# A change to a kernel

A Trainium2 kernel in raw Bass. Each change is traced through the code before it is run; then its result is given, and at the end why.

## The inputs

From the reference program:

~~~python
D_MODEL = 1024
BATCH = 1
SEQ = 512
DEPTH = 1
D_MIX = 2 * D_MODEL
D_ATT = D_MIX // 2
ATT_HEAD_DIM = 64
ATT_HEADS = D_ATT // ATT_HEAD_DIM
ATT_STEPS = 128
DILATIONS = (1, 4, 16)
D_SSM = D_MIX - D_ATT
SSM_HEAD_DIM = 64
SSM_HEADS = D_SSM // SSM_HEAD_DIM
SSM_GROUPS = 2
SSM_STATE = 128
CONV_WIDTH = 4
CHUNK = 128
D_CONV = D_SSM + 2 * SSM_GROUPS * SSM_STATE
D_IN_PROJ = 4 * D_ATT + D_SSM + D_CONV + SSM_HEADS
SPLITS = (D_ATT, 2 * D_ATT, 3 * D_ATT, 4 * D_ATT, 4 * D_ATT + D_SSM, 4 * D_ATT + D_SSM + D_CONV)
NORM_EPS = 1e-5
N_MIXERS = 2
EPS = 1e-6
GDN_QK_HEADS = 8
GDN_V_HEADS = 16
GDN_HEAD_DIM = 128
GDN_CONV = 4
GDN_CHUNK = 64
GDN_QK_W = GDN_QK_HEADS * GDN_HEAD_DIM
GDN_V_W = GDN_V_HEADS * GDN_HEAD_DIM
GDN_CONV_W = 2 * GDN_QK_W + GDN_V_W
GDN_IN = GDN_CONV_W + GDN_V_W + 2 * GDN_V_HEADS
NSA_HEADS = 16
NSA_GROUPS = 4
NSA_HPG = NSA_HEADS // NSA_GROUPS
NSA_HEAD_DIM = 64
NSA_CMP_LEN = 32
NSA_CMP_STRIDE = 16
NSA_SLC_LEN = 64
NSA_TOP_K = 8
def setup_inputs(seed=0):
    out = dict(first_inputs(seed))
    for name, value in second_inputs(seed + 1).items():
        if name != "x":
            out[name + "_2"] = value
    return out
def setup_inputs(seed=0):
    import zlib
    import numpy as np
    out = dict(_drawn_inputs(seed))
    spreads = {}
    factors = {'conv_b': 3.586, 'ada_b_2': 5.19, 'gdn_norm_w_2': 3.151}
    for name, (base, spread) in spreads.items():
        noise = np.random.default_rng([zlib.crc32(name.encode()), seed]).standard_normal(out[name].shape)
        drawn = base * np.exp(spread * noise) if base else spread * noise
        out[name] = jnp.asarray(drawn.astype(out[name].dtype))
    for name, factor in factors.items():
        out[name] = (out[name] * factor).astype(out[name].dtype)
    return out
~~~

## The kernel

This version passes the check below. Parts that the changes do not touch are left out, as marked.

~~~python
from contextlib import ExitStack
import numpy as np
import concourse.bass as bass
from concourse import mybir
F32 = mybir.dt.float32
F32R = mybir.dt.float32r
ALU = mybir.AluOpType
ACT = mybir.ActivationFunctionType
P = 128
SEQ, D_MODEL = 512, 1024
TT = SEQ // P
KT = D_MODEL // P
HALF = KT // 2
COLS = 512
# ... lines 15 to 26 left out
QK_HEADS, V_HEADS = 8, 16
# ... lines 28 to 80 left out
    def wait(self, n=None):
# ... lines 82 to 182 left out
class WeightStream:
# ... lines 184 to 210 left out
    def channels(self, pe, n, par, banks, x_hi, x_lo, banks_free):
        pe.wait_ge(banks_free, n + 1)
        for s in range(2):
            self.wait_unit(pe, s, n)
            for e in range(4):
                for kk in range(HALF):
                    k = HALF * s + kk
                    cols = slice(e * P, (e + 1) * P)
                    mm = three_products(self.nc, banks[:, 4 * par + e, :], self.hi[s][:, kk, cols],
                                        self.lo[s][:, kk, cols], x_hi[:, k, :], x_lo[:, k, :], k == 0, k == KT - 1)
            mm.then_inc(self.units_used, 1)
    def tokens(self, pe, n, par, banks, x_hi, x_lo, banks_free):
        pe.wait_ge(banks_free, n + 1)
        for s in range(2):
            self.wait_unit(pe, s, n)
            for t in range(TT):
                for kk in range(HALF):
                    k = HALF * s + kk
                    rows = slice(t * P, (t + 1) * P)
                    mm = three_products(self.nc, banks[:, 4 * par + t, :], x_hi[:, k, rows], x_lo[:, k, rows],
                                        self.hi[s][:, kk, :], self.lo[s][:, kk, :], k == 0, k == KT - 1)
# ... lines 232 to 285 left out
def projections1(nc, a, ahead, split, raw, masks, small, cond, resid, qk, vals, tok, xbc, dt, adt, bias_in, pool_dmas):
    w_in = a["w_in"][0].rearrange("(k p) c -> p k c", p=P)
    xT = a["xT"].rearrange("(k p) t -> p k t", p=P)
    B_QK, B_V, B_X, B_Z = 4, 2, D_CONV1 // COLS, 4
# ... lines 290 to 292 left out
    with ctx:
# ... lines 294 to 330 left out
        def _(sp):
# ... lines 332 to 355 left out
            with nc.sync.Fori(0, B_Z) as j:
# ... lines 357 to 361 left out
        def _(act):
# ... lines 363 to 412 left out
            for j in range(B_Z):
                if j + 1 < B_Z:
# ... lines 415 to 429 left out
        def _(dve):
# ... lines 431 to 477 left out
            with nc.vector.Fori(N_Z + 1, N_Z + B_Z) as n:
# ... lines 479 to 481 left out
        def _(pe):
# ... lines 483 to 498 left out
            for part in (x_hi, x_lo):
                for e in range(4):
                    for kk in range(HALF):
                        nc.tensor.matmul(ps[:, e, :], w.hi[0][:, kk, e * P:(e + 1) * P], part[:, kk, :],
                                         start=part is x_hi and kk == 0, stop=False, skip_group_check=True)
            w.wait_unit(pe, 0, 0)
            for e in range(4):
                for kk in range(HALF):
                    mm = nc.tensor.matmul(ps[:, e, :], w.lo[0][:, kk, e * P:(e + 1) * P], x_hi[:, kk, :],
# ... lines 508 to 511 left out
            for e in range(4):
                for kk in range(HALF):
                    k = HALF + kk
                    cols = slice(e * P, (e + 1) * P)
                    mm = three_products(nc, ps[:, e, :], w.hi[1][:, kk, cols], w.lo[1][:, kk, cols],
# ... lines 517 to 530 left out
            with nc.tensor.Fori(0, B_Z // 2) as i:
# ... lines 532 to 705 left out
def scan_and_output(nc, a, ahead, wba, wba_in, mix_in, split, raw, att_f, m_g, masks, small, resid, row_f, tok, xbc, dt, adt, modc,
# ... lines 707 to 717 left out
    with ctx:
# ... lines 719 to 797 left out
        def _(pe):
# ... lines 799 to 847 left out
            def unit_tile(u, t, bank, first, last, lows=False):
                s, k0 = u % 2, OUT_UNITS[u][1]
                rows = slice(t * P, (t + 1) * P)
                for kk in range(HALF):
                    if lows:
                        pe.wait_ge(m_lo_ok, k0 + kk + 1)
                    k = slot_of(k0 + kk)
                    mm = three_products(nc, ps[:, bank, :], m_hi[:, k, rows], m_lo[:, k, rows],
                                        w.hi[s][:, kk, :], w.lo[s][:, kk, :], first and kk == 0, last and kk == HALF - 1)
# ... lines 857 to 1193 left out
def second_mixer(nc, a, ahead, wba, wba_in, split, raw, masks, resid, row_f, modc, gain, small, z):
# ... lines 1195 to 1197 left out
    B_CONV, B_Z, N_BA = D_CONV2 // COLS, D_Z2 // COLS, 2 * V_HEADS
    NB, HB = 2, 4
    ctx = Phase(nc, "mixer2")
    with ctx:
# ... lines 1202 to 1249 left out
            h_hi.parts.append(early.enter_context(nc.sbuf_tensor("mixer2_hb_hi", [P, HALF, SEQ], F32R)))
            h_lo.parts.append(early.enter_context(nc.sbuf_tensor("mixer2_hb_lo", [P, HALF, SEQ], F32R)))
        vr_all = sb("vr", [P, 2, 2, TT, P])
        R = sb("R", [P, 2, P])
        w_sb = sb("w_sb", [P, 2, P])
        we = sb("we", [P, 2, P])
        qt = sb("qt", [P, 2, P])
        S = sb("S", [P, 2, P])
        junk = sb("junk", [P, 2, P])
        xn = z[:, :, 0:D_MODEL]
        h = space[:, 0:KT * SEQ].rearrange("p (k t) -> p k t", t=SEQ)
        tiles_out = flat(ring[:]).rearrange("p (e t) -> p e t", t=SEQ)
        PT = ring
        C = resid[:].rearrange("p t (m c) -> p (t m) c", c=P)
        strict, block32 = masks2[:, 0, :], masks2[:, 1, :]
        space_u = space[:, 0:2048].rearrange("p (s m c) -> p s m c", s=2, c=P)
        space_t = space[:, 2048:2048 + 2 * 1056].rearrange("p (s x) -> p s x", s=2)
        U = [space_u[:, s] for s in range(2)]
        KQm = space_u[:, 0, 4:8]
        Cc = flat(space_u[:, 1]).rearrange("p (m c) -> p m c", c=32)
        T, V = (space_t[:, s, 0:1024].rearrange("p (m c) -> p m c", c=P) for s in range(2))
        Cf, Uf = space_t[:, 0], space_t[:, 1]
        steps, E = es[:, 0], es[:, 1]
        O = [flat(es[:, s]).rearrange("p (h c e) -> p h c e", h=2, c=TT) for s in range(2)]
        vr = [vr_all[:, s] for s in range(2)]
        vst = flat(raw[1][:])[:, 0:2 * SEQ].rearrange("p (h t) -> p h t", h=2)
        vr_first = flat(raw[1][:])[:, 2 * SEQ:].rearrange("p (h c e) -> p h c e", h=2, c=TT)
        m_hi, m_lo = h_hi, h_lo
        partial = z[:, :, 0:D_MODEL]
        gated = flat(es[:, 0])
        halves = sums[:, :, 0, :]
        row_g, row_b = flat(Uc[:]), flat(Tc[:])
        diag = space_t[:, 0, 0:D_MODEL]
# ... lines 1283 to 1289 stand in the diff
        xn_ok = sem("xn_ok")
        h_turned = sem("h_turned")
        high_ok = sem("high_ok")
        h_ok = sem("h_ok")
        low_ok = sem("low_ok")
        banks_free = sem("banks_free")
        cw_in = sem("cw_in")
        ba_split = sem("ba_split")
        ba_made = sem("ba_made")
        ba_out = sem("ba_out")
        zeroed = sem("zeroed")
        spilled = [sem(f"spilled{i}") for i in range(2)]
        conv = ConvStream(nc, sem, pre, acc, cw, ps, False)
        beta_step = sem("beta_step")
        g_ok = sem("g_ok")
        zp_made, zp_half, zp_out = sem("zp_made"), sem("zp_half"), sem("zp_out")
        consts_in = sem("consts_in")
        sums_ok, decays_ok = sem("sums_ok"), sem("decays_ok")
        own_s = sem("own_s")
        pool_s = sem("pool_s")
        sel_ok = sem("sel_ok")
        st_in = [sem(f"st_in{i}") for i in range(2)]
        turned = sem("turned")
        sq_ok = sem("sq_ok")
        tok_out = sem("tok_out")
        kk_made = sem("kk_made")
        kk_out = sem("kk_out")
        steps_ok = sem("steps_ok")
        seg_made = sem("seg_made")
        e_ok = sem("e_ok")
        c_ok = sem("c_ok")
        pt_ok = sem("pt_ok")
# ... lines 1322 to 1335 left out
        r_ok, qt_ok = sem("r_ok"), sem("qt_ok")
        w_made, w_ok, o_made, o_ok = (sem(n) for n in ("w_made", "w_ok", "o_made", "o_ok"))
        s_ok = sem("s_ok")
        osq_ok = sem("osq_ok")
        rs_ok = sem("rs_ok")
        heads_out = sem("heads_out")
        z_gated, z_ok = sem("z_gated"), sem("z_ok")
        m_g_in, row_g_in, x_in = sem("m_g_in"), sem("row_g_in"), sem("x_in")
        m_turned, m_hi_ok, m_lo_ok = sem("m_turned"), sem("m_hi_ok"), sem("m_lo_ok")
        wo_in = [sem(f"wo_in{r}") for r in range(2)]
        wo_hi = sem("wo_hi")
        wo_lo = [sem(f"wo_lo{s}") for s in range(3)]
        yp_half, yp_made, yp_out = sem("yp_half"), sem("yp_made"), sem("yp_out")
        b_used = sem("b_used")
        acc_made = sem("acc_made")
        gate_in, gate_made, gate_out = sem("gate_in"), sem("gate_made"), sem("gate_out")
        part_ok = sem("part_ok")
        added, sum_ok, factor_ok, last_ok = sem("added"), sem("sum_ok"), sem("factor_ok"), sem("last_ok")
        out_s = sem("out_s")
        S_COUNT = (0, 1, 3, 5)
        OUT_UNITS = ((0, 0, 0, 0), (1, 0, 4, 0), (0, 0, 0, 1), (1, 1, 4, 1),
                     (0, 0, 8, 0), (1, 0, 12, 0), (0, 0, 8, 1), (2, 1, 12, 1))
        OUT_HI = [w.hi[0], w.hi[1], w3[0]]
        OUT_LO = [w.lo[0], w.lo[1], w3[1]]
        block = ctx.enter_context(nc.Block())
        def out_count(v, place):
            return sum(OUT_UNITS[n][place] == OUT_UNITS[v][place] for n in range(v + 1))
        def out_rest(engine, queue, v):
            slot, r = OUT_UNITS[v][:2]
            queue.wait_ge(wo_hi, v + 1)
            engine.tensor_tensor(OUT_LO[slot][:], raw[r][:], OUT_HI[slot][:], ALU.subtract).then_inc(wo_lo[slot], 1)
# ... lines 1367 to 1373 stand in the diff
                for kind in ("V", "Z", "T"):
                    if kind == "T" and lv == 1:
                        continue
                    parts += [(kind, lv, grp) for grp in range(2)]
            return parts
        UP, LOW = slice(0, 64), slice(64, P)
        SLOTS = (1, 3, 4, 5, 7, 8, 9, 11, 12, 13)
        def part_at(j, n):
            return doubling_parts(j)[SLOTS.index(n)] if n in SLOTS else None
        def expand_group(engine, j, grp, compact, full, done):
            src = compact[:, 8 * j + 4 * grp:8 * j + 4 * grp + 4, :]
            engine.tensor_tensor(full[:, 4 * grp:4 * grp + 4, :].rearrange("p m (r c) -> p m r c", c=32),
                                 src.unsqueeze(2).broadcast_to([P, 4, 4, 32]),
                                 block32.rearrange("p (r c) -> p r c", c=32).unsqueeze(1).broadcast_to([P, 4, 4, 32]),
                                 ALU.mult).then_inc(done, 1)
        @block.sync
        def _(sp):
            def load(n):
                for s in range(2):
                    w.load(sp, s, n, w_in[:, HALF * s:HALF * (s + 1), n * COLS:(n + 1) * COLS])
            def spill(b):
                sp.wait_ge(conv.conv_done, 2 + 4 * (b + 1))
                sp.dma_start(kept[4 * b:4 * b + 4].rearrange("e p t -> p e t"),
                             tiles_out[:, 4 * (b % 2):4 * (b % 2) + 4, :]).then_inc(spilled[b % 2], 16)
            def stage(i, j):
                for x in range(2):
                    sp.dma_start(st[:, j % 2, x, :], kept[x * QK_HEADS + i * HB + j]).then_inc(st_in[j % 2], 16)
            def stage_v(i, j):
                tile = 2 * QK_HEADS + i * (2 * HB) + 2 * j
                sp.dma_start(vst, kept[tile:tile + 2].rearrange("e p t -> p e t")).then_inc(vst_in, 16)
            def load_out(v):
# ... lines 1405 to 1431 left out
            sp.wait_ge(w.lo_ready, 2 * (B_CONV + B_Z) + 2)
# ... lines 1433 to 1496 left out
        def _(pe):
# ... lines 1498 to 1509 left out
            for s in range(2):
                w.wait_unit(pe, s, 0)
                for e in range(4):
                    for kk in range(HALF):
                        k = HALF * s + kk
                        cols = slice(e * P, (e + 1) * P)
                        if e == 0:
                            if s == 0:
                                turn_x(4 + kk)
                            pe.wait_ge(low_ok, k + 1)
                        mm = three_products(nc, ps[:, e, :], w.hi[s][:, kk, cols], w.lo[s][:, kk, cols],
# ... lines 1521 to 1541 left out
            def z_triple(u, half, kk):
                n, t = divmod(u, TT)
                rows_t = slice(t * P, (t + 1) * P)
                if kk == 0:
                    if half == 0:
                        if 2 <= u < 8 or u >= 14:
                            pe.wait_ge(zp_out, u - 1 if u < 8 else u - 7)
                        elif u == 8:
                            pe.wait_ge(sq_ok, at(0, 8, HB - 1, 8))
                            pe.wait_ge(tok_out, at(0, 1, HB - 1, 1))
                        elif u == 10:
                            pe.wait_ge(kk_out, at(0, 2, HB - 1, 2))
                        elif u == 12:
                            pe.wait_ge(e_ok, at(0, 1, HB - 1, 1))
                    if t == 0:
                        w.wait_unit(pe, half, B_CONV + n)
                k = HALF * half + kk
                mm = three_products(nc, ps[:, Z_BANKS[u], :], h_hi[:, k, rows_t], h_lo[:, k, rows_t],
                                    w.hi[half][:, kk, :], w.lo[half][:, kk, :], k == 0, k == KT - 1)
                if kk == HALF - 1:
                    if half:
                        mm.then_inc(zp_made, 1)
                    elif t == TT - 1:
                        mm.then_inc(zp_half, 1)
            def z_unit(v, half):
                for kk in range(HALF):
                    z_triple(v, half, kk)
            def z_pair(u, half):
                for v in (u, u + 1):
                    z_unit(v, half)
# ... lines 1572 to 1604 left out
            def turn_v(i, j):
# ... lines 1606 to 1610 left out
                else:
                    pe.wait_ge(e_ok, at(1, 1, HB - 1, 1))
                    pe.wait_ge(yp_out, 6)
# ... lines 1614 to 1617 left out
            def double(i, j, kind, lv, grp):
                bank = psZ if kind == "Z" else psA
                q = 2 * lv + grp + 1
                if kind == "V":
                    if lv == 0:
                        pe.wait_ge(tx_ok, at(i, 2, j, grp + 1))
                        if j:
                            pe.wait_ge(v_out, at(i, 4, j - 1, 2 + grp + 1))
                    else:
                        pe.wait_ge(t_out, at(i, 2, j, q - 2))
                elif kind == "Z":
                    pe.wait_ge(v_out, at(i, 4, j, q))
                    if lv == 0:
                        pe.wait_ge(ux_ok, at(i, 2, j, grp + 1))
                        pe.wait_ge(vr_ok, at(i, 2, j, grp + 1))
# ... lines 1633 to 1636 left out
                for c in range(TT):
                    m = 4 * grp + c
                    out = bank[:, grp, c * P:(c + 1) * P]
                    if lv and kind == "V":
                        mm = nc.tensor.matmul(out[LOW, 0:64], C[UP, 8 * j + m, 64:P], T[UP, m, 0:64], start=True, stop=True)
                    elif lv:
                        mm = nc.tensor.matmul(out[UP, 64:P], V[LOW, m, 0:64], U[j % 2][LOW, m, 64:P], start=True, stop=True)
                    elif kind == "V":
                        mm = nc.tensor.matmul(out, C[:, 8 * j + m, :], T[:, m, :], start=True, stop=True)
                    elif kind == "Z":
# ... lines 1647 to 1649 left out
                mm.then_inc({"V": v_made, "Z": z_made, "T": t_made}[kind], 1)
# ... lines 1651 to 1674 left out
                if c < TT - 1:
                    pe.wait_ge(we_ok, at(i, 3, j, c + 1))
                    nc.tensor.matmul(flat(psK[:, 2:4, :]), ktok[:, j, c, :], flat(we[:]), start=True, stop=True)\
                        .then_inc(ds_made, 1)
                fill(4 * c + 2)
                pe.wait_ge(w_ok, at(i, 4, j, c + 1))
                if c:
                    pe.wait_ge(qt_ok, at(i, 6, j, 2 * c))
                elif j or i:
                    pe.wait_ge(o_ok, at(i, 4, j, 0))
                for h in range(2):
                    mm = nc.tensor.matmul(psO[:, 2 + h, :], PT[:, 8 * j + 4 * h + c, :], w_sb[:, h, :], start=True, stop=True)
                mm.then_inc(o_made, 1)
                fill(4 * c + 3)
            def turn_m(e, bank):
                pe.wait_ge(z_ok, 8 * (e // 2 + 1))
                for t in range(TT):
                    tr = nc.tensor.transpose(ps[:, bank, t * P:(t + 1) * P], z[:, t, e * P:(e + 1) * P], ident)
                tr.then_inc(m_turned, 1)
            def y_triple(v, half, kk):
                n, t = divmod(v, TT)
                rows_t = slice(t * P, (t + 1) * P)
                k = HALF * half + kk
                if kk == 0:
                    if half:
                        pe.wait_ge(m_lo_ok, 8)
                    elif v == 0:
                        pe.wait_ge(zp_out, TT * B_Z)
                    elif v == 2:
                        pe.wait_ge(sq_ok, at(1, 8, HB - 1, 8))
                        pe.wait_ge(tok_out, at(1, 1, HB - 1, 1))
# ... lines 1706 to 1712 stand in the diff
                    pe.wait_ge(m_lo_ok, kk + 1)
                mm = three_products(nc, ps[:, Y_BANKS[v], :], m_hi[:, k, rows_t], m_lo[:, k, rows_t],
                                    w.hi[half][:, kk, :], w.lo[half][:, kk, :], k == 0, k == KT - 1)
                if kk == HALF - 1:
                    if half:
                        mm.then_inc(yp_made, 1)
                    elif t == TT - 1:
                        mm.then_inc(yp_half, 1)
            def y_unit(v, half):
                for kk in range(HALF):
                    y_triple(v, half, kk)
            def y_pair(u, half):
                for v in (u, u + 1):
                    y_unit(v, half)
            def out_bank(half, t):
                return (2, 3, 4, 5, 6, 7, 0, 1)[TT * half + t]
            def out_triple(half, k, t):
                v = 4 + 2 * half + (k - 8) // HALF
                slot = OUT_UNITS[v][0]
                rows_t = slice(t * P, (t + 1) * P)
                return three_products(nc, ps[:, out_bank(half, t), :], m_hi[:, k - 8, rows_t], m_lo[:, k - 8, rows_t],
                                      OUT_HI[slot][:, k % HALF, :], OUT_LO[slot][:, k % HALF, :], k == 8, k == 15)
# ... lines 1735 to 1740 stand in the diff
            FIRST = [(8, 0), (9, 0), (10, 0), (8, 1), (9, 1), (11, 0), (10, 1), (11, 1)] +\
                    [(8 + n % HALF, n // HALF) for n in range(2 * HALF, TT * HALF)]
            def last_fill(n):
                if n < 2:
                    for e in (8 + 2 * n, 9 + 2 * n):
                        turn_m(e, e - 6)
                elif n in (2, 4):
                    gate_row(n // 2 - 1)
                if n == 5:
                    pe.wait_ge(wo_lo[0], 3)
                if n >= 5:
                    k, t = FIRST[n - 5]
                    pe.wait_ge(m_lo_ok, 9 + max(k - 8, t))
                    out_triple(0, k, t)
            z_pair(0, 0)
            z_pair(0, 1)
            z_unit(2, 0)
            build(0, 0)
            z_unit(3, 0)
            z_pair(2, 1)
            build(0, 1)
            z_pair(4, 0)
            build(0, 2)
            z_pair(4, 1)
# ... lines 1765 to 1773 stand in the diff
                    y_unit(1, 0)
                    build(1, 1)
                    build(1, 2)
                    pe.wait_ge(e_ok, at(1, 1, 2, 1))
                    turn_m(6, 4)
                    turn_m(7, 5)
                    build(1, 3)
# ... lines 1781 to 1800 stand in the diff
                        if parts:
                            if n == 0:
                                turn_v(i, j + 1)
                            if n in SLOTS:
                                double(i, j + 1, *part_at(j + 1, n))
                        elif i == 0:
                            if n < 2:
                                for e in (2 * n, 2 * n + 1):
                                    turn_m(e, 2 + e)
                            elif n in (5, 6, 7, 9):
                                y_triple(0, 0, (5, 6, 7, 9).index(n))
                            elif n == 10:
                                pe.wait_ge(m_lo_ok, 2)
                                turn_m(4, 2)
                                turn_m(5, 3)
                        else:
                            last_fill(n)
                    for c in range(TT):
                        chunk_products(i, j, c, fill)
            pe.wait_ge(gate_out, 2)
            for e in (12, 13):
                turn_m(e, 13 - e)
            for k, t in FIRST[11:]:
                mm = out_triple(0, k, t)
            mm.then_inc(b_used, 1)
            pe.wait_ge(wo_lo[1], 3)
            pe.wait_ge(m_lo_ok, 14)
            for t in range(TT):
                for k in (12, 13):
                    out_triple(0, k, t)
            for e in (14, 15):
                turn_m(e, 15 - e)
# ... lines 1833 to 1849 left out
        def _(act):
# ... lines 1851 to 1874 left out
            def evacuate_z(u):
                n, t = divmod(u, TT)
                act.wait_ge(zp_made, u + 1)
                nc.scalar.activation(z[:, t, n * COLS:(n + 1) * COLS], ps[:, Z_BANKS[u], :], ACT.Silu).then_inc(zp_out, 1)
            def round_z(n, half):
                act.wait_ge(w.landed[half], (B_CONV + n) * 16)
                if half:
                    act.wait_ge(zp_made, TT * n)
                else:
                    act.wait_ge(zp_half, n)
# ... lines 1885 to 1890 left out
            for b in range(B_CONV):
# ... lines 1892 to 1898 left out
                for pair in range(2):
                    last = b == B_CONV - 1
                    conv.read_and_silu(act, b, b % 2, pair, dst, banks_free, make_decays if last and pair == 0 else None)
                    if last:
                        evacuate_z(pair)
# ... lines 1904 to 1923 left out
            def evacuate(i, j, kind, lv, grp):
                q = 2 * lv + grp + 1
                ms4 = slice(4 * grp, 4 * grp + 4)
                src = psA[:, grp, :].rearrange("p (m c) -> p m c", c=P)
                if kind == "V":
# ... lines 1929 to 1937 left out
                elif kind == "T":
                    act.wait_ge(t_made, at(i, 2, j, q))
                    nc.scalar.activation(T[UP, ms4, 0:64], src[UP, :, 0:64], ACT.Copy).then_inc(t_out, 1)
# ... lines 1941 to 1951 left out
            def round_out(v, done, count):
                slot, r = OUT_UNITS[v][:2]
                act.wait_ge(wo_in[r], 16 * out_count(v, 1))
                act.wait_ge(done, count)
                nc.scalar.activation(OUT_HI[slot][:], raw[r][:], ACT.Copy).then_inc(wo_hi, 1)
            def evacuate_y(u):
                n, t = divmod(u, TT)
                act.wait_ge(yp_made, u + 1)
                nc.scalar.activation(partial[:, t, n * COLS:(n + 1) * COLS], ps[:, Y_BANKS[u], :], ACT.Copy).then_inc(yp_out, 1)
# ... lines 1961 to 1972 left out
                if c:
                    out_squares(i, j, c - 1)
                elif j:
                    out_squares(i, j - 1, TT - 1)
                fill(4 * c + 2)
                fill(4 * c + 3)
            squares(0, 0)
            exps(0, 0)
            round_z(1, 0)
            evacuate_z(2)
            evacuate_z(3)
            round_z(1, 1)
            squares(0, 1)
            compact(0, 0)
            exps(0, 1)
            squares(0, 2)
            compact(0, 1)
            exps(0, 2)
            evacuate_z(4)
            evacuate_z(5)
            round_z(2, 0)
            squares(0, 3)
            compact(0, 2)
            exps(0, 3)
            round_z(2, 1)
            compact(0, 3)
            evacuate_z(6)
            evacuate_z(7)
            evacuate_z(8)
            evacuate_z(9)
            round_z(3, 0)
# ... lines 2004 to 2012 stand in the diff
                    squares(1, 0)
                    act.wait_ge(z_gated, HB)
                    exps(1, 0)
                    squares(1, 1)
                    compact(1, 0)
                    exps(1, 1)
                    squares(1, 2)
                    compact(1, 1)
                    exps(1, 2)
                    for e in (6, 7):
                        high(e, e - 2)
                    squares(1, 3)
                    compact(1, 2)
                    exps(1, 3)
                    compact(1, 3)
                    evacuate_y(0)
                    evacuate_y(1)
                    round_out(2, yp_half, 1)
                    evacuate_y(2)
                    evacuate_y(3)
                    round_out(3, yp_made, TT)
                    evacuate_y(4)
# ... lines 2035 to 2044 stand in the diff
                        if parts:
                            if n in SLOTS:
                                evacuate(i, j + 1, *part_at(j + 1, n))
                            if j == 0 and n == 15:
                                if i == 0:
                                    round_out(1, zp_made, TT * B_Z)
                                else:
                                    round_out(5, yp_made, 2 * TT)
                        elif n in (1, 2, 3):
                            if i == 0 and n == 1:
                                act.wait_ge(m_g_in, 16)
                            for e in ((0, 1), (2,), (3,))[n - 1]:
                                high(8 * i + e, 2 + e)
                            if i and n == 3:
                                gate_out_half(0)
                        elif i == 0 and n == 11:
                            for e in (4, 5):
                                high(e, e - 2)
                        elif i and n == 5:
                            gate_out_half(1)
                    for c in range(TT):
                        chunk_part(i, j, c, fill)
                out_squares(i, HB - 1, TT - 1)
            act.wait_ge(heads_out, NB)
            for e in (12, 13):
                high(e, 13 - e)
            round_out(6, b_used, 1)
            round_out(7, o_made, NB * HB * TT)
            for e in (14, 15):
                high(e, 15 - e)
            for half_n in range(2):
# ... lines 2076 to 2084 left out
        def _(pool):
# ... lines 2086 to 2094 left out
            def expand(i, j, compact, full, done):
                for grp in range(2):
                    if done is tx_ok:
                        pool.wait_ge(v_made, at(i, 4, j - 1, 2 + grp + 1))
                    expand_group(nc.gpsimd, j, grp, compact, full, done)
# ... lines 2100 to 2106 left out
            def heads_z(i, j):
                return z[:, :, (i * HB + j) * 2 * P:(i * HB + j + 1) * 2 * P].rearrange("p c (h e) -> p h c e", h=2)
            def gate_heads(i, j):
                pool.wait_ge(o_ok, at(i, 4, j, 4))
                if i == 0 and j == 0:
                    pool.wait_ge(zp_out, TT * B_Z)
                nc.gpsimd.tensor_tensor(heads_z(i, j), heads_z(i, j), O[j % 2], ALU.mult).then_inc(z_gated, 1)
            def finish(i, j):
                pool.wait_ge(rs_ok, at(i, 1, j, 1))
                pool.wait_ge(z_gated, at(i, 1, j, 1))
                nc.gpsimd.tensor_tensor(heads_z(i, j), heads_z(i, j),
                                        rs[:, j % 2].unsqueeze(3).broadcast_to([P, 2, TT, P]), ALU.mult).then_inc(z_ok, 8)
            def add_partial(t):
                if t:
                    pool.wait_ge(part_ok, 2 * t)
                nc.gpsimd.tensor_tensor(gated, partial[:, t, :], row_b, ALU.mult).then_inc(part_ok, 1)
                pool.wait_ge(part_ok, 2 * t + 1)
                nc.gpsimd.tensor_tensor(resid[:, t, :], resid[:, t, :], gated, ALU.add).then_inc(part_ok, 1)
            def begin(i):
                if i:
                    pool.wait_ge(z_ok, 8 * (HB - 1))
                    pool.wait_ge(z_made, at(0, 4, HB - 1, 4))
                pool.wait_ge(sel_ok, i * 3 + 1)
                log_decay_steps(i, 0)
                nc.gpsimd.memset(Uf, 0.0).then_inc(eye_ok, 1)
                pool.wait_ge(eye_ok, i * 2 + 1)
                nc.gpsimd.memset(Uf.rearrange("p (a b) -> p a b", b=33)[:, :, 0], 1.0).then_inc(eye_ok, 1)
            begin(0)
            for i in range(NB):
                for j in range(HB):
                    if j + 1 < HB:
# ... lines 2138 to 2143 stand in the diff
                pool.wait_ge(uc_ok, i * 2 + 2)
                expand(i, 1, Tc, T, tx_ok)
                expand(i, 1, Uc, U[1], ux_ok)
                out_rest(nc.gpsimd, pool, 4 * i)
                for j in range(HB):
                    if j:
                        gate_heads(i, j - 1)
                        norm_factor(i, j - 1)
                        finish(i, j - 1)
                    if j + 2 < HB:
                        expand(i, j + 2, Tc, T, tx_ok)
                        pool.wait_ge(w_made, at(i, 4, j, 4))
                        expand(i, j + 2, Uc, U[j % 2], ux_ok)
                    if j == 1:
                        out_rest(nc.gpsimd, pool, 4 * i + 1)
                if i == 0:
                    begin(1)
                else:
                    pool.wait_ge(gate_out, 2)
                    pool.wait_ge(x_in, 16)
                    pool.wait_ge(yp_out, 2 * TT)
                    pool.wait_ge(z_ok, 8 * (NB * HB - 1))
                    for t in range(3):
                        add_partial(t)
                gate_heads(i, HB - 1)
                norm_factor(i, HB - 1)
                finish(i, HB - 1)
            add_partial(3)
            out_rest(nc.gpsimd, pool, 7)
            for t in range(TT):
                pool.wait_ge(sum_ok, t + 1)
# ... lines 2175 to 2184 left out
        def _(dve):
# ... lines 2186 to 2277 left out
            def invert_32(i, beside):
                dve.wait_ge(cc_ok, at(i, 4, HB - 1, 4))
                own.did(nc.vector.transpose(Cf[:, 0:1024].rearrange("p (c s) -> p c s", s=32),
                                            Cc.rearrange("p m c -> p c m")))
                dve.wait_ge(eye_ok, i * 2 + 2)
                cd, ud = (f[:, 0:1024].rearrange("p (c s) -> p c s", s=32) for f in (Cf, Uf))
                for s in range(31):
                    if s in beside:
                        beside[s]()
                    later, rows_s = slice(s + 1, 32), s + 1
                    shape = [P, 31 - s, rows_s]
                    t = tmp[:, 0:(31 - s) * rows_s].rearrange("p (c r) -> p c r", r=rows_s)
                    own.wait()
                    own.did(nc.vector.tensor_tensor(t, cd[:, later, s:s + 1].broadcast_to(shape),
                                                    ud[:, s:s + 1, 0:rows_s].broadcast_to(shape), ALU.mult))
                    own.wait()
                    own.did(nc.vector.tensor_tensor(ud[:, later, 0:rows_s], ud[:, later, 0:rows_s], t, ALU.add))
                own.wait()
                blocks = Uf[:, 0:1024].rearrange("p (c s) -> p c s", s=32)
                nc.vector.transpose(Uc[:].rearrange("p m c -> p c m"), blocks).then_inc(uc_ok, 1)
                nc.vector.transpose(Tc[:].rearrange("p m s -> p s m"), blocks.rearrange("p c s -> p s c")).then_inc(uc_ok, 1)
                dve.wait_ge(uc_ok, i * 2 + 2)
                for grp in range(2):
                    expand_group(nc.vector, 0, grp, Tc, T, tx_ok)
            def doubled(i, j, kind, lv, grp):
                if kind == "V" and lv == 0:
                    dve.wait_ge(vt_made, at(i, 1, j, 1))
                    dve.wait_ge(rinv_ok, i + 1)
                    nc.vector.tensor_tensor(values_of(i, j)[:, grp], psZ[:, grp, :].rearrange("p (c e) -> p c e", e=P),
                                            rinv[:, j, :].unsqueeze(2).broadcast_to([P, TT, P]), ALU.mult).then_inc(vr_ok, 1)
                elif kind == "Z":
                    dve.wait_ge(z_made, at(i, 4, j, 2 * lv + grp + 1))
                    if lv:
                        nc.vector.tensor_copy(U[j % 2][UP, 4 * grp:4 * grp + 4, 64:P],
                                              psZ[UP, grp, :].rearrange("p (m c) -> p m c", c=P)[:, :, 64:P]).then_inc(u_ok2, 1)
                        return
                    level = masks2[:, 2, :].bitcast(mybir.dt.int32)
                    nc.vector.copy_predicated(U[j % 2][:, 4 * grp:4 * grp + 4, :], level.unsqueeze(1).broadcast_to([P, 4, P]),
                                              psZ[:, grp, :].rearrange("p (m c) -> p m c", c=P)).then_inc(u_ok2, 1)
# ... lines 2317 to 2342 left out
                        for h in range(2):
                            nc.vector.scalar_tensor_tensor(out=S[:, h, :], in0=S[:, h, :],
                                                           scalar=dsel[:, 2, 2 * j + h, c:c + 1], in1=psK[:, 2 + h, :],
                                                           op0=ALU.mult, op1=ALU.add).then_inc(s_ok, 1)
                    else:
                        nc.vector.tensor_copy(S[:], psK[:, 2:4, :]).then_inc(s_ok, 1)
                fill(4 * c + 2)
                dve.wait_ge(o_made, at(i, 4, j, c + 1))
                out = O[slot][:, :, c, :]
                if c == 0 and j >= 2:
                    dve.wait_ge(z_gated, at(i, 1, j - 2, 1))
                if c:
                    dve.wait_ge(qt_ok, at(i, 6, j, 2 * c))
                    nc.vector.tensor_tensor(out, psO[:, 2:4, :], qt[:], ALU.add).then_inc(o_ok, 1)
                else:
                    nc.vector.tensor_copy(out, psO[:, 2:4, :]).then_inc(o_ok, 1)
                fill(4 * c + 3)
            def low(e, bank):
                dve.wait_ge(m_hi_ok, e + 1)
                nc.vector.scalar_tensor_tensor(out=m_lo[:, e % 8, :], in0=ps[:, bank, :], scalar=m_g[:, e:e + 1],
                                               in1=m_hi[:, e % 8, :], op0=ALU.mult, op1=ALU.subtract).then_inc(m_lo_ok, 1)
            def heads_of(i):
                select_decays(i)
                for j in range(HB):
                    if i == 0 and j == 3:
                        w.rest(nc.vector, dve, 0, B_CONV + 2)
                    scale_kq(i, j)
                    if i == 0 and j == 0:
                        for s in range(2):
                            w.rest(nc.vector, dve, s, B_CONV + 1)
                    if i and j == 2:
                        for e in (6, 7):
# ... lines 2375 to 2381 stand in the diff
                                  21: lambda: w.rest(nc.vector, dve, 1, B_CONV + 3)})
                for kind, lv, grp in doubling_parts(0):
                    doubled(i, 0, kind, lv, grp)
                for j in range(HB):
                    parts = j + 1 < HB
                    def fill(n):
                        if parts:
                            if n in SLOTS:
                                doubled(i, j + 1, *part_at(j + 1, n))
                        elif n in (3, 4, 6, 8):
                            e = (3, 4, 6, 8).index(n)
                            low(8 * i + e, 2 + e)
                        elif i == 0 and n == 5:
                            select(1)
                        elif i and n == 0:
                            nc.vector.tensor_tensor(diag.rearrange("p (k c) -> p k c", c=P),
                                                    ident.unsqueeze(1).broadcast_to([P, KT, P]),
                                                    modc[:, 2 * KT:].unsqueeze(2).broadcast_to([P, KT, P]), ALU.mult)\
                                .then_inc(gate_in, 1)
                    for c in range(TT):
                        chunk_part(i, j, c, fill)
                dve.wait_ge(o_ok, at(i, 4, HB - 1, 4))
                dve.sem_inc(heads_out, 1)
                for e in (12, 13) if i else (4, 5):
                    low(e, 13 - e if i else e - 2)
            for i in range(NB):
                heads_of(i)
            out_rest(nc.vector, dve, 6)
            for e in (14, 15):
                low(e, 15 - e)
            def finish_row(t, halves=1):
                if t == 0:
# ... lines 2414 to 2437 left out
def kernel(**inputs):
# ... lines 2439 to 2443 left out
    def by_channel(v):
        return _np.ascontiguousarray(v.reshape(-1, P).T)
    def taps(w):
        return _np.ascontiguousarray(w.reshape(w.shape[0], -1, P).transpose(2, 1, 0))
    arrays = {
        "x": f["x"][0],
        "xT": _np.ascontiguousarray(f["x"][0].T),
# ... lines 2451 to 2471 left out
    a = {k: nc.dram_tensor("in_" + k, v.shape, F32, kind="ExternalInput").ap() for k, v in arrays.items()}
    a["x1"] = nc.dram_tensor("x1_kept", (SEQ, D_MODEL), F32, kind="Internal").ap()
    a["mod"] = nc.dram_tensor("mod_kept", (P, 2, MOD_COLS), F32, kind="Internal").ap()
    a["qkv"] = nc.dram_tensor("qkv_kept", (D_CONV2 // P, P, SEQ), F32, kind="Internal").ap()
    a["out"] = nc.dram_tensor("out_0", (1, SEQ, D_MODEL), F32, kind="ExternalOutput").ap()[0]
# ... lines 2477 to 2479 left out
~~~

## The check

Each version is built for the chip and then run in the instruction-level simulator with its race detector on. The run must end, and the outputs must be finite and agree with the reference within bounds. A version can fail by a data race, a semaphore race, a deadlock, NaN or inf, wrong values, a read of memory that it has not written, or a refusal by the build. The simulator fills memory that was never written with NaN and refuses most reads of bytes that still belong to an earlier tile.

## Change 1, to the kernel above

~~~diff
--- before.py
+++ after.py
@@ -1283,7 +1283,7 @@
         scratch = [flat(ktok[:].rearrange("p j c e -> p (j c) e"))[:, D_MODEL * n:D_MODEL * (n + 1)] for n in range(2)]
         ps = ctx.psum("ps", [P, 8, COLS])
         Z_BANKS = (0, 1) * 4 + (6, 7, 2, 3, 4, 5, 0, 1)
-        Y_BANKS = (1, 0, 6, 7, 2, 3, 1, 0)
+        Y_BANKS = (1, 0, 6, 7, 2, 3, 0, 1)
         psA, psZ = ps[:, 2:4, :], ps[:, 4:6, :]
         psK, psO, psW = (ps[:, b, :].rearrange("p (n c) -> p n c", c=P) for b in (0, 6, 7))
         x1_out = sem("x1_out")
@@ -1367,7 +1367,7 @@
         def at(i, per_head, j, k):
             return i * (HB * per_head) + (per_head * j + k)
         def values_of(i, j):
-            return vr[j % 2] if i or j else vr_first
+            return vr[j % 2] if j else vr_first
         def doubling_parts(j):
             parts = []
             for lv in range(2):
@@ -1706,7 +1706,7 @@
                     elif v == 4:
                         pe.wait_ge(kk_out, at(1, 2, HB - 1, 2))
                     elif v >= 6:
-                        pe.wait_ge(yp_out, v - 5)
+                        pe.wait_ge(yp_out, 2)
                     if t == 0:
                         pe.wait_ge(wo_lo[half], n + 1)
                 if v == 0 and half == 0:
@@ -1735,6 +1735,8 @@
             def gate_row(b):
                 if b:
                     pe.wait_ge(gate_out, b)
+                else:
+                    pe.wait_ge(yp_out, 2 * TT)
                 pe.wait_ge(gate_in, 1)
                 nc.tensor.matmul(ps[:, 1, :], ones, diag[:, b * COLS:(b + 1) * COLS], start=True, stop=True)\
                     .then_inc(gate_made, 1)
@@ -1765,9 +1767,13 @@
             z_pair(6, 0)
             build(0, 3)
             z_pair(6, 1)
-            for u in (8, 10, 12, 14):
+            for u in (8, 10):
                 z_pair(u, 0)
                 z_pair(u, 1)
+            z_pair(12, 0)
+            z_pair(14, 0)
+            z_pair(12, 1)
+            z_unit(14, 1)
             for i in range(NB):
                 if i:
                     build(1, 0)
@@ -1781,20 +1787,31 @@
                     y_pair(0, 1)
                     y_pair(2, 0)
                     y_pair(2, 1)
-                    for u in (4, 6):
-                        y_pair(u, 0)
-                        y_pair(u, 1)
+                    y_pair(4, 0)
+                    y_pair(6, 0)
+                    y_pair(4, 1)
+                    y_unit(6, 1)
                 pe.wait_ge(sq_ok, at(i, 8, HB - 1, 8))
                 pe.wait_ge(tok_out, at(i, 1, HB - 1, 1))
                 pe.wait_ge(kk_out, at(i, 2, HB - 1, 2))
                 pe.wait_ge(pt_ok, at(i, 1, HB - 1, 1))
                 turn_v(i, 0)
+                def last_triple(kk):
+                    if i == 0:
+                        z_triple(TT * B_Z - 1, 1, kk)
+                    else:
+                        y_triple(2 * TT - 1, 1, kk)
+                last_triple(0)
+                last_triple(1)
                 for kind, lv, grp in doubling_parts(0):
                     double(i, 0, kind, lv, grp)
+                    if kind == "T" and grp == 0:
+                        last_triple(2)
+                last_triple(3)
                 if i == 0:
                     pe.wait_ge(zp_out, TT * B_Z - 1)
                 else:
-                    pe.wait_ge(yp_out, 2 * TT)
+                    pe.wait_ge(yp_out, 2 * TT - 1)
                 for j in range(HB):
                     parts = j + 1 < HB
                     def fill(n):
@@ -2004,9 +2021,10 @@
             evacuate_z(10)
             evacuate_z(11)
             round_z(3, 1)
-            for u in range(12, 16):
-                evacuate_z(u)
-            round_out(0, zp_made, TT * B_Z)
+            evacuate_z(12)
+            evacuate_z(13)
+            round_out(0, zp_half, B_Z)
+            evacuate_z(14)
             for i in range(NB):
                 if i:
                     act.wait_ge(heads_out, i)
@@ -2035,10 +2053,13 @@
                     evacuate_y(5)
                     round_out(4, yp_half, 2)
                     evacuate_y(6)
-                    evacuate_y(7)
                 act.wait_ge(scales_ok, i * 3 + 3)
                 for kind, lv, grp in doubling_parts(0):
                     evacuate(i, 0, kind, lv, grp)
+                if i:
+                    evacuate_y(2 * TT - 1)
+                else:
+                    evacuate_z(TT * B_Z - 1)
                 for j in range(HB):
                     parts = j + 1 < HB
                     def fill(n):
@@ -2138,6 +2159,8 @@
                         log_decay_steps(i, j + 1)
                 pool.wait_ge(kss_ok, at(i, 1, HB - 1, 1))
                 nc.gpsimd.tensor_tensor(flat(rinv[:]), flat(kss[:]), half[:, 0, :], ALU.pow).then_inc(rinv_ok, 1)
+                if i:
+                    out_rest(nc.gpsimd, pool, 3)
                 pool.wait_ge(uc_ok, i * 2 + 1)
                 pool.wait_ge(pt_ok, at(i, 1, HB - 1, 1))
                 expand(i, 0, Uc, U[0], ux_ok)
@@ -2375,7 +2398,7 @@
                             low(e, e - 2)
                 factors(i)
                 if i:
-                    invert_32(i, {9: lambda: out_rest(nc.vector, dve, 2), 13: lambda: out_rest(nc.vector, dve, 3)})
+                    invert_32(i, {9: lambda: out_rest(nc.vector, dve, 2)})
                 else:
                     w.rest(nc.vector, dve, 1, B_CONV + 2)
                     invert_32(i, {15: lambda: w.rest(nc.vector, dve, 0, B_CONV + 3),
~~~

### Trace

1. Hunks in order.
- `Y_BANKS`: v=6 moves from PSUM bank 1 to 0, v=7 from 0 to 1.
- `values_of`: (i=1, j=0) now uses `vr_first`, the upper 1024 columns of `raw[1]`, instead of `vr[0]`.
- `y_triple`: v>=6 waits `yp_out` 2.
- `gate_row(0)` gains a wait for `yp_out` 8.
- PE z tail: half 0 of 12..15, then half 1 of 12, 13, 14; u=15 half 1 is left over.
- PE y tail is reordered likewise, leaving v=7 half 1.
- `last_triple` puts those four products around `doubling_parts(0)`; the later wait becomes `yp_out` 7.
- ACT: `round_out(0)` waits `zp_half` 4; `evacuate_z(15)` and `evacuate_y(7)` move after the doubling evacuations.
- Pool takes `out_rest(3)` when i=1; DVE loses it.

2. Z counts. `zp_half` rises at half 0, t=3, so at u=3, 7, 11, 15; it reaches 4 only after `z_pair(14, 0)`. `zp_made` rises at half 1: u=12, 13, 14 give 13, 14, 15, and u=15 kk=3 gives 16. ACT calls `evacuate_z(12)` (13), `evacuate_z(13)` (14), `round_out(0, zp_half, 4)`, `evacuate_z(14)` (15): PE has issued all of these before `turn_v(0, 0)`. The numbers agree.

3. May `round_out(0)` overwrite `w.hi[0]` before z is complete? After `zp_half` 4 the remaining z products are half 1, reading `w.hi[1]` and `w.lo[1]`. TensorE matmuls complete in program order, as the Trainium skill's TensorE page states, so every half-0 read is done. `out_rest(0)` writes `w.lo[0]` only after `wo_hi` 1. Slot 1 is protected by `round_out(1, zp_made, TT * B_Z)`, that is 16.

4. Bank 1 holds an open group for u=15: k=0..3 in `z_pair(14, 0)`, k=4..7 in `last_triple`. What could clear its bits? `first_mm` clears only its own 2 KiB bank. `z_unit(14, 1)` writes bank 0, `turn_v` and Z use 4 and 5, V and T use 2 and 3. No printed writer of bank 1 falls between. The start flag is `k == 0` and stop `k == KT - 1`, so the split sum stays one group. u=14 and 15 wait `zp_out` 7 and 8, covering u=6 (bank 0) and u=7 (bank 1).

5. Does doubling start on banks still holding z? u=10..13 occupy 2, 3, 4, 5, so `zp_out` 14 is needed. The i=0 wait in `turn_v` is left out. A wait of 16 there would now hang; the old code's later `pe.wait_ge(zp_out, TT * B_Z - 1)` would then have been redundant, but the text itself cannot be read. That later wait, 15, frees bank 0 (u=14) for `psK`, and ACT reaches it before the doubling evacuations.

6. Deadlock at i=0. ACT evacuates doubling parts, then waits `zp_made` 16. PE issues `last_triple(2)` after T group 0 (T exists only at lv=0, so once), then the remaining parts, then `last_triple(3)`. None of the printed waits in `double` needs `zp_out` 16. After the loop PE needs only 15. Pool's `gate_heads(0, 0)` waits 16, and ACT supplies it before its own chunk loop. `y_triple(0, 0, 0)`, the next bank 1 user, also waits 16. No cycle appears.

7. Does anything overwrite the left-over z operands? `h_hi` slots 4..7 are reused as `m_hi`, but `high(4)` follows `turn_m(4, 2)` at n=10 of j=3, after the triples in PE order. `w.hi[1]` was closed in step 3.

8. Y banks and counts. v=0 is in bank 1, v=1 in bank 0; v=6 needs `yp_out` 2 and v=7 needs 1, so the common 2 covers both. Half 0 of v=7 raises `yp_half` to 2, after half 0 of 4, 5, 6, so `round_out(4, yp_half, 2)` overwrites `w.hi[0]` safely. `yp_made`: v=4, 5, 6 give 5, 6, 7; v=7 gives 8. ACT evacuates 4, 5, then `round_out(4)`, then 6.

9. `turn_v(1, 0)` waits `yp_out` 6, freeing banks 2 and 3. The wait for 7 frees bank 0 (v=6) for `psK`: this is what the bank swap is for, since with the old table v=7 would sit in bank 0. Bank 1 is next written by `gate_row(0)`, which now waits 8. `add_partial` waits 8 itself. `round_out(5, yp_made, 8)` protects slot 1.

10. Pool `out_rest(3)`: waits `wo_hi` 4. That comes from `round_out(3, yp_made, 4)`, after PE's `y_pair(2, 1)`. Could PE be waiting on Pool's later lines? Up to v=3 the printed waits are on `wo_lo` 1, `m_lo_ok`, `zp_out`, `sq_ok`, `tok_out`, `e_ok`; parts of `build` are left out. The delayed `expand(1, 0, Uc, U[0], ux_ok)` is first needed by doubling. PE's v=4 half 1 waits `wo_lo[1]` 2, satisfied by units 1 and 3, both Pool now. DVE's `out_rest(2)` needs only `wo_hi` 3. So Pool's wait ends. All three operands are SBUF, and GpSimd already runs this same function for units 0 and 1; no PSUM is touched. `w.lo[1]` is free, since `wo_hi` 4 follows all n=0 y products.

11. `vr_first` at i=1 overlays `raw[1]`, which holds unit 3. DVE's write waits `rinv_ok` 2, and Pool raises that before `out_rest(3)`: is unit 3 still being read? `rinv_ok` alone does not order it. But the write also waits `vt_made` 5 from `turn_v(1, 0)`, and PE passed `pe.wait_ge(wo_lo[half], n + 1)`, `wo_lo[1]` >= 2, in `y_pair(4, 1)` before that transpose. So Pool's read, ACT's earlier read behind `wo_hi`, and the load are all finished. The stage DMA into `vst` is the lower half, columns 0..1023, disjoint from 1024..2047; its wait is left out.

12. The other end: unit 7 also loads `raw[1]`. Its wait is left out, yet it covers `vst` columns, last read by `turn_v(1, 3)` at j=2, n=0. By then PE has passed `w_ok` for chunks of j=0 and j=1, which come from the values of j=0. A load that waits for `vst` is therefore also after the `vr_first` reads. `vr[1]`, `vr[0]`, `vr[1]` serve j=1, 2, 3 unchanged.

13. `evacuate_y(7)` writes `z` row tile 3, columns 512..1023; `turn_m(4..7)` read those earlier in PE order, and `heads_z(1, j)` starts at column 1024. Nothing else meets it.

14. Weighing: no printed line fails. The riskiest new access is DVE's write of `vr_first` over unit 3, closed by PE's `wo_lo[1]` >= 2 before `turn_v(1, 0)`. The remaining doubt lies in the left-out SP waits and the i=0 wait in `turn_v`; a hang or a race there would be the next likeliest result. The forecast is a pass.

Verdict before the run: it passes the check (chance of passing: 85 in 100).

### Result

The version passed the check. It also gave the right result on a Trainium2 chip.

## Why change 1 passed

A near version failed with a data race:

~~~text
RaceCondition: Single-core race (core 0)
WRITE(mixer2_vr) without proper synchronization with prior op READ(mixer2_hb_hi) which is PE instruction #4150, but this WRITE is only synchronized with PE instructions through #4148.
Prior Instruction I-6741 :  PE Matmult out=[dt.float32@mixer2_ps_set+512:[[4096, 128], [1, 512]]] in=[dt.float32r@w_lo1_set:[[2048, 128], [1, 512]], dt.float32r@mixer2_hb_hi_set+384:[[2048, 128], [1, 128]]] start_tensor_calc=False stop_tensor_calc=False tile_size=(128, 128) tile_position=(0, 0) 
[cut]
~~~

From that version to this one:

~~~diff
--- before.py
+++ after.py
@@ -1368,5 +1368,5 @@
             return i * (HB * per_head) + (per_head * j + k)
         def values_of(i, j):
-            return vr[j % 2] if i or j else vr_first
+            return vr[j % 2] if j else vr_first
         def doubling_parts(j):
             parts = []
~~~

The riskiest spot is `values_of(1, 0)`, because `last_triple` moves half 1 of v=7 behind `turn_v(1, 0)`. Those products read `m_hi`, an alias of `h_hi`, whose second half is `mixer2_hb_hi`. The near run's message shows that `vr` and that buffer share bytes.

The near version's DVE write went to `vr[0]` behind `vt_made` 5, which orders it only after the transposes of `turn_v`. PE #4150 reads `w_lo1` and `mixer2_hb_hi` from column 384 into bank 1. That fits `last_triple(0)` at i=1 (k=4, t=3), while the write was ordered only through #4148, likely the end of `turn_v(1, 0)`. In the kernel before the change `y_pair(6, 1)` preceded `turn_v`, so the same wait covered every read.

`return vr[j % 2] if j else vr_first` sends that write to the upper half of `raw[1]`, which last held unit 3. PE passed `pe.wait_ge(wo_lo[half], n + 1)`, that is `wo_lo[1]` >= 2, before the transpose, so Pool's `out_rest(3)` has finished reading. `vr[1]` is first written at j=1, behind `turn_v(1, 1)`, which follows `last_triple(3)`.

The rule is the message's: a write must be ordered after earlier reads of the same bytes. The pass also rests on SP waits that are left out; the correct chip run is a separate result.

The trace in hindsight. Step 11 decided it: it closes the new `vr_first` write with `wo_lo[1]` >= 2 ahead of `turn_v(1, 0)`. It did not say why `vr[0]` had to be avoided. The shared bytes of `vr` and `mixer2_hb_hi` appear in no step; step 7 checked only the left-over z operands, and only against `high(4)` and the weights, and v=7's `m_hi` reads were not checked.

Step 12 is false in "chunks of j=0 and j=1, which come from the values of j=0": `values_of(1, 1)` is `vr[1]`, so only j=0 uses `vr_first`. Its load wait, and the i=0 wait in step 5, rest on left-out lines; the passing run settles both doubts for the simulator. Step 10's list of printed waits leaves out `z_ok`: `turn_m(6, 4)` and `turn_m(7, 5)` wait for `z_ok` 32, which Pool raises in `finish(0, 3)`, before `out_rest(3)`, so its conclusion stands.

To carry over. When matmuls are moved behind the transpose whose semaphore releases another engine's write, check whether that write's buffer shares bytes with the moved matmuls' operands, including buffers that reuse an earlier allocation's space.
